# A change to a kernel

A Trainium2 kernel in Tile. Each change is traced through the code before it is run; then its result is given, and at the end why.

## The inputs

From the reference program:

~~~python
D_MODEL = 2048
BATCH = 1
SEQ = 256
DEPTH = 1
N_MIXERS = 3
GRID_W = 64
BRANCH_W = D_MODEL
NORM_EPS = 1e-6
POOL_WINDOWS = (2, 4, 8, 16)
N_POOL_GROUPS = 4
POOL_GROUP_DIM = BRANCH_W // N_POOL_GROUPS
GLA_HEADS = 4
GLA_KEY_W = D_MODEL // 2
GLA_VAL_W = BRANCH_W
GLA_DK = GLA_KEY_W // GLA_HEADS
GLA_DV = GLA_VAL_W // GLA_HEADS
GLA_LOWRANK = 16
GLA_TAU = 16.0
GLA_CHUNK = 64
ATTN_HEAD_DIM = 128
ATTN_HEADS = BRANCH_W // ATTN_HEAD_DIM
ATTN_KV_HEADS = 4
ATTN_GROUP = ATTN_HEADS // ATTN_KV_HEADS
ATTN_Q_W = ATTN_HEADS * ATTN_HEAD_DIM
ATTN_KV_W = ATTN_KV_HEADS * ATTN_HEAD_DIM
ATTN_BLOCK = 128
ROPE_AXIS_DIM = ATTN_HEAD_DIM // 2
ROPE_THETA = 10000.0
DEPTH_2 = 2
CHUNK = 64
N_MIXERS_2 = 2
EPS = 1e-6
A_HEADS = 16
A_HEAD_DIM = 128
A_INNER = A_HEADS * A_HEAD_DIM
CONV_K = 4
B_HEADS = 16
B_HEAD_DIM = 128
B_INNER = B_HEADS * B_HEAD_DIM
LEFT_CHUNKS = 8
BAND = (LEFT_CHUNKS + 1) * CHUNK
REL_CLIP = 256
_drawn_inputs = setup_inputs
def setup_inputs(seed=0):
    out = dict(first_inputs(seed))
    for name, value in second_inputs(seed + 1).items():
        if name != "x":
            out[name + "_2"] = value
    return out
def setup_inputs(seed=0):
    import zlib
    import numpy as np
    out = dict(_drawn_inputs(seed))
    spreads = {}
    factors = {'b_mod': 3.402,
     'norm_w_2': 3.201,
     'a_out_norm_w_2': 5.351,
     'b_q_norm_w_2': 8.0,
     'b_k_norm_w_2': 8.0}
    for name, (base, spread) in spreads.items():
        noise = np.random.default_rng([zlib.crc32(name.encode()), seed]).standard_normal(out[name].shape)
        drawn = base * np.exp(spread * noise) if base else spread * noise
        out[name] = __import__('jax').numpy.asarray(drawn.astype(out[name].dtype))
    for name, factor in factors.items():
        out[name] = (out[name] * factor).astype(out[name].dtype)
    return out
~~~

## The kernel

This version passes the check below. Parts that the changes do not touch are left out, as marked.

~~~python
from collections import deque
from contextlib import ExitStack
import concourse.bass as bass
import concourse.tile as tile
from concourse import mybir
from concourse._compat import with_exitstack
F32 = mybir.dt.float32
F32R = mybir.dt.float32r
I32 = mybir.dt.int32
AF = mybir.ActivationFunctionType
ALU = mybir.AluOpType
PSUM = bass.MemoryType.PSUM
DRAM = bass.MemoryType.DRAM
T = 256
D = 2048
P = 128
NCH = D // P
EPS = 1e-6
HG = 4
NG = 4
RAW = 5
HL = 3
LD = 5
LA = 2
LEAD = 4
BUDGET = 2.5
PRI = 400
@with_exitstack
def kernel_body(
    ctx: ExitStack,
    tc: tile.TileContext,
    x, c, w_mod, b_mod, pool_w_in, pool_w_grp, pool_scale, pool_w_out, final_norm_g,
    norm_w, a_w_in, a_conv_w, a_a_log, a_dt_bias, a_out_norm_w, a_w_out,
# ... lines 34 to 36 left out
):
    nc = tc.nc
    V, S, G, TE = nc.vector, nc.scalar, nc.gpsimd, nc.tensor
    const = ctx.enter_context(tc.tile_pool(name="const", bufs=1))
    wp = ctx.enter_context(tc.tile_pool(name="wp", bufs=1))
    actp = ctx.enter_context(tc.tile_pool(name="actp", bufs=1))
    psA = ctx.enter_context(tc.tile_pool(name="psA", bufs=4, space=PSUM))
    psS = ctx.enter_context(tc.tile_pool(name="psS", bufs=3, space=PSUM))
    psT = ctx.enter_context(tc.tile_pool(name="psT", bufs=1, space=PSUM))
    drp = ctx.enter_context(tc.tile_pool(name="drp", bufs=2, space=DRAM))
    pools = [ExitStack(), ExitStack(), ExitStack()]
    def ct(shape, name, dt=F32):
        return const.tile(shape, dt, name=name)
    def small(shape=None, name="s", dt=F32):
        return psS.tile(shape or [P, 512], dt, name=name, tag="s")
    def acc(name="acc"):
        return psA.tile([P, 512], F32, name=name, tag="acc")
    def rsq(dst, src, shape, nm):
        tmp = const.tile(shape, F32, name=nm, tag=nm)
        V.tensor_scalar(dst.bitcast(I32), src.bitcast(I32), 1, None, op0=ALU.logical_shift_right)
        V.tensor_scalar(dst.bitcast(I32), dst.bitcast(I32), -1.0, float(0x5F3759DF),
                        op0=ALU.mult, op1=ALU.add)
        for _ in range(3):
            V.tensor_tensor(tmp, dst, dst, op=ALU.mult)
            V.scalar_tensor_tensor(tmp, tmp, -0.5, src, op0=ALU.mult, op1=ALU.mult)
            V.scalar_tensor_tensor(dst, tmp, 1.5, dst, op0=ALU.add, op1=ALU.mult)
    def row_bcast(dst, cols):
        ps = small()
        for m in range(2):
            TE.matmul(ps[:, m * P:(m + 1) * P], cols[:, m:m + 1].to_broadcast([P, P]), ident,
                      start=True, stop=True)
        S.copy(dst, ps[:, 0:T])
    first, second = deque(), deque()
    def pump(budget):
        while budget > 0:
            q = first if first else second
            if not q:
                return
            try:
                budget -= next(q[0])
            except StopIteration:
                q.popleft()
    def drain(q):
        while q:
            g = q.popleft()
            for _ in g:
                pass
    act_h = [None] * NCH
    act_l = [None] * NCH
    def split(k, src):
        h = actp.tile([P, T], F32R, name=f"ah{k}", tag=f"ah{k}")
        l = actp.tile([P, T], F32R, name=f"al{k}", tag=f"al{k}")
        S.copy(h, src)
        V.tensor_tensor(l, src, h, op=ALU.subtract)
        act_h[k], act_l[k] = h, l
    def mm3(o, ah, al, bh, bl, start, stop):
        TE.matmul(o, ah, bh, start=start, stop=False)
        TE.matmul(o, ah, bl, start=False, stop=False)
        TE.matmul(o, al, bh, start=False, stop=stop)
    class Half:
        def __init__(self, unit, src, kg, half):
            self.unit, self.src, self.kg, self.half = unit, src, kg, half
        def load(self):
            r0 = self.kg * 512 + self.half * 256
            self.raw = wp.tile([P, 2, 512], F32, name="raw", tag="raw", bufs=RAW)
            nc.sync.dma_start(
                self.raw, self.src[r0:r0 + 256, self.unit.c0:self.unit.c0 + 512].rearrange("(k p) f -> p k f", p=P))
        def prep(self):
            self.hi = wp.tile([P, 2, 512], F32R, name="whi", tag="whi", bufs=HL)
            self.lo = wp.tile([P, 2, 512], F32R, name="wlo", tag="wlo", bufs=HL)
            with tc.high_priority(PRI):
                S.copy(self.hi, self.raw)
                V.tensor_tensor(self.lo, self.raw, self.hi, op=ALU.subtract)
        def mult(self):
            u = self.unit
            u.begin()
            i = u.halves.index(self)
            f, l = i == 0, i == len(u.halves) - 1
            hi, lo = self.hi, self.lo
            if u.kind == "as":
                for m in range(2):
                    ms = slice(m * P, (m + 1) * P)
                    for k in range(2):
                        kk = self.kg * 4 + self.half * 2 + k
                        mm3(u.ps[m], act_h[kk][:, ms], act_l[kk][:, ms], hi[:, k], lo[:, k],
                            f and k == 0, l and k == 1 and u.close)
            else:
                for j in range(4):
                    cs = slice(j * P, (j + 1) * P)
                    for k in range(2):
                        kk = self.kg * 4 + self.half * 2 + k
                        ah, al = u.act(kk) if u.act else (act_h[kk], act_l[kk])
                        mm3(u.ps[j // 2][:, (j % 2) * T:(j % 2 + 1) * T], hi[:, k, cs], lo[:, k, cs], ah, al,
                            f and k == 0 and j % 2 == 0, l and k == 1 and j % 2 == 1)
            if u.after:
                u.after(i)
            if l:
                u.end()
    class Unit:
        def __init__(self, kind, src, c0, kgs, done, before=None, after=None, act=None, close=True):
            self.kind, self.c0, self.done, self.before, self.after = kind, c0, done, before, after
            self.act, self.close = act, close
            self.ps = None
            self.halves = [Half(self, src, kg, h) for kg in kgs for h in range(2)]
        def begin(self):
            if self.ps is None:
                if self.before:
                    self.before()
                self.ps = [acc(), acc()]
        def end(self):
            ps = self.ps
            if self.kind == "ws":
                ps = [p.rearrange("p (a t) -> p a t", a=2) for p in ps]
            first.append(self.done(ps))
    items = []
    def add(u):
        items.extend(u.halves)
    p1 = pools[0].enter_context(tc.tile_pool(name="p1", bufs=1))
    ident = ct([P, P], "ident")
    nc.sync.dma_start(ident, ident_d)
    v1r = p1.tile([P, P], F32, name="v1r")
    v2r = p1.tile([P, P], F32, name="v2r")
    v3r = p1.tile([P, P], F32, name="v3r")
    def rows(ap):
        return ap.rearrange("o (k p) -> (o k) p", p=P)
# ... lines 162 to 166 left out
    cw_rows = a_conv_w.rearrange("o t (k p) -> (o t k) p", p=P)
    nc.gpsimd.dma_start(v2r, cw_rows[0:128])
    nc.gpsimd.dma_start(v3r[0:64], cw_rows[128:192])
    nc.gpsimd.dma_start(v3r[64:65], a_out_norm_w)
    nc.gpsimd.dma_start(v3r[65:66], b_q_norm_w)
    nc.gpsimd.dma_start(v3r[66:67], b_k_norm_w)
    xtok = []
    for m in range(2):
        for hf in range(2):
            xt = wp.tile([P, D // 2], F32, name=f"xtok{m}{hf}", tag=("whi", "wlo")[m], bufs=HL)
            nc.sync.dma_start(xt, x[0, m * P:(m + 1) * P, hf * 1024:(hf + 1) * 1024])
            xtok.append(xt)
    win = p1.tile([P, 2, 4, T], F32, name="win")
    flipm = ct([P, P], "flipm")
    kle = ct([P, P], "kle")
    kgt = ct([P, P], "kgt")
    alog = ct([P, 16], "alog")
    dtb = ct([P, 16], "dtb")
# ... lines 185 to 189 left out
    nc.gpsimd.dma_start(win, win_d)
    ones = ct([P, P], "ones")
    V.memset(ones, 1.0)
    vc1 = ct([P, P], "vc1")
    pv = small()
    TE.transpose(pv[:, 0:128], v1r, ident)
    S.copy(vc1, pv[:, 0:128])
    cT = vc1[:, 0:16]
    bmT = vc1[:, 16:64]
    fgT = vc1[:, 80:96]
    nw0T = vc1[:, 96:112]
    nw1T = vc1[:, 112:128]
    csil = ct([P, 16], "csil")
    th0 = ct([P, 16], "th0")
    S.activation(th0, cT, AF.Tanh, scale=0.5)
    V.tensor_scalar(th0, th0, 0.5, 0.5, op0=ALU.mult, op1=ALU.add)
    V.tensor_tensor(csil, th0, cT, op=ALU.mult)
# ... lines 207 to 211 left out
    V.tensor_tensor(fgnw, fgT, nw0T, op=ALU.mult)
# ... lines 213 to 221 left out
    def late_constants():
        pv2 = small()
        TE.transpose(pv2[:, 0:128], v2r, ident)
        TE.transpose(pv2[:, 128:128 + 67], v3r[0:67], ident[0:67, 0:67])
        S.activation(cwh.rearrange("p a b -> p (a b)"), pv2[:, 0:192], AF.Copy, scale=0.5)
        S.activation(onwh, pv2[:, 192:193], AF.Copy, scale=0.5)
        S.copy(kwc, pv2[:, 194:195])
        V.scalar_tensor_tensor(qkw, pv2[:, 193:194], float(P) ** -0.5, kwc, op0=ALU.mult, op1=ALU.mult)
        V.tensor_copy(kgt_r, kgt)
        V.tensor_copy(ones_r, ones)
        yield 0.6
    ss = ct([P, 2, 2], "ss")
    s0 = ct([P, 2], "s0")
    r0 = ct([P, 2], "r0")
    junk = p1.tile([P, D // 2], F32, name="junk")
    for m in range(2):
        for hf in range(2):
            S.activation(junk, xtok[2 * m + hf], AF.Square, accum_out=ss[:, m, hf:hf + 1])
    V.tensor_tensor(s0, ss[:, :, 0], ss[:, :, 1], op=ALU.add)
    V.tensor_scalar(s0, s0, 1.0 / D, EPS, op0=ALU.mult, op1=ALU.add)
    rsq(r0, s0, [P, 2], "rq2")
    Rb0 = p1.tile([P, T], F32, name="Rb0")
    row_bcast(Rb0, r0)
    res = []
    xn = []
    for k2 in range(NCH // 2):
        ps = small()
        for a in range(2):
            k = 2 * k2 + a
            for m in range(2):
                kc = (k % 8) * P
                TE.transpose(ps[:, a * T + m * P:a * T + (m + 1) * P],
                             xtok[2 * m + k // 8][:, kc:kc + P], ident)
        for a in range(2):
            k = 2 * k2 + a
            r = actp.tile([P, T], F32, name=f"res{k}", tag=f"res{k}")
            S.copy(r, ps[:, a * T:(a + 1) * T])
            res.append(r)
            n_ = p1.tile([P, T], F32, name=f"xn{k}")
            V.tensor_tensor(n_, r, Rb0, op=ALU.mult)
            xn.append(n_)
    sc1 = ct([P, 16], "sc1")
    sh = ct([P, 16], "sh")
    gate = ct([P, 16], "gate")
    def column_sums(a, w):
        ps = small()
        for j in range(w):
            TE.matmul(ps[:, j:j + 1], a[:, j * P:(j + 1) * P], ones[:, 0:1], start=True, stop=True)
        return ps
    def modulate(q):
        def done(a):
            ps = column_sums(a, 8)
            qs = slice(4 * q, 4 * q + 4)
            V.tensor_tensor(sc1[:, qs], ps[:, 4:8], bsc1[:, qs], op=ALU.add)
            V.tensor_tensor(sh[:, qs], ps[:, 0:4], bmT[:, qs], op=ALU.add)
            for k in range(4 * q, 4 * q + 4):
                h = p1.tile([P, T], F32, name="htmp", tag="ytmp", bufs=2)
                V.tensor_scalar(h, xn[k], sc1[:, k:k + 1], sh[:, k:k + 1], op0=ALU.mult, op1=ALU.add)
                split(k, h)
        return done
    def gating(q):
        def done(a):
            ps = column_sums(a, 8)
            qs = slice(8 * q, 8 * q + 8)
            V.tensor_tensor(gate[:, qs], ps[:, 0:8], bmT[:, 32 + 8 * q:40 + 8 * q], op=ALU.add)
        return done
    class Mod:
        def __init__(self, st, kk):
            self.st, self.kk = st, kk
        def load(self):
            self.raw = wp.tile([P, 2, 512], F32, name="raw", tag="raw", bufs=RAW)
            rs = slice(self.kk * P, (self.kk + 1) * P)
            ca, cb = self.st["cols"]
            if cb == ca + 512:
                nc.sync.dma_start(self.raw, w_mod[rs, ca:ca + 1024].rearrange("p (a f) -> p a f", a=2))
            else:
                nc.sync.dma_start(
                    self.raw,
                    w_mod[rs, :].rearrange("p (a f) -> p a f", f=cb - ca)[:, ca // (cb - ca):ca // (cb - ca) + 2,
                                                                         ca % (cb - ca):ca % (cb - ca) + 512])
        def prep(self):
            raw = self.raw.rearrange("p a f -> p (a f)")
            if self.kk == 0:
                self.st["a"] = p1.tile([P, 1024], F32, name="macc", tag="macc", bufs=2)
                V.tensor_scalar(self.st["a"], raw, csil[:, 0:1], None, op0=ALU.mult)
            else:
                V.scalar_tensor_tensor(self.st["a"], raw, csil[:, self.kk:self.kk + 1], self.st["a"],
                                       op0=ALU.mult, op1=ALU.add)
            if self.kk == NCH - 1:
                self.st["done"](self.st["a"])
        def mult(self):
            pass
    mods = []
    for q in range(4):
        st_ = {"cols": (q * 512, 2048 + q * 512), "done": modulate(q)}
        mods += [Mod(st_, kk) for kk in range(NCH)]
    for q in range(2):
        st_ = {"cols": (4096 + q * 1024, 4096 + q * 1024 + 512), "done": gating(q)}
        mods += [Mod(st_, kk) for kk in range(NCH)]
    u_sb = [[None] * 4 for _ in range(2)]
    g_sb = [[None] * 2 for _ in range(4)]
    pooled = {}
    def window(i):
        tiles = []
        for a in range(2):
            ps = small()
            for b in range(2):
                cs = slice((2 * a + b) * P, (2 * a + b + 1) * P)
                o = ps[:, b * T:(b + 1) * T]
                TE.matmul(o, u_sb[0][i][:, cs], win[:, 0, i, :], start=True, stop=False)
                TE.matmul(o[:, 120:T], u_sb[1][i][:, cs], win[:, 1, i, 120:T], start=False, stop=True)
            h = p1.tile([P, 2, T], F32R, name="plh", tag="plh", bufs=4)
            l = p1.tile([P, 2, T], F32R, name="pll", tag="pll", bufs=4)
            psv = ps.rearrange("p (b t) -> p b t", b=2)
            S.copy(h, psv)
            V.tensor_tensor(l, psv, h, op=ALU.subtract)
            tiles.append((h, l))
            yield 0.6
        pooled[i] = tiles
    def u_done(q, n):
        def done(pss):
            for m in range(2):
                if q == 0:
                    u_sb[m][n] = p1.tile([P, 512], F32, name=f"u{m}{n}")
                    S.copy(u_sb[m][n], pss[m])
                else:
                    V.tensor_tensor(u_sb[m][n], pss[m], u_sb[m][n], op=ALU.add)
                    yield 0.6
            if q == 3:
                yield from window(n)
        return done
    def g_done(q, n):
        def done(pss):
            for a in range(2):
                if q == 0:
                    g_sb[n][a] = p1.tile([P, 2, T], F32, name=f"g{n}{a}")
                    S.copy(g_sb[n][a], pss[a])
                else:
                    V.tensor_tensor(g_sb[n][a], pss[a], g_sb[n][a], op=ALU.add)
                    yield 0.6
                if q == 3:
                    gt_ = p1.tile([P, 2, T], F32, name="gth", tag="gth", bufs=2)
                    S.activation(gt_, g_sb[n][a], AF.Tanh, scale=0.5)
                    V.scalar_tensor_tensor(g_sb[n][a], gt_, 1.0, g_sb[n][a], op0=ALU.add, op1=ALU.mult)
                    yield 0.6
        return done
    def mix_done(i):
        def done(pss):
            for j in range(4):
                kk = 4 * i + j
                y = p1.tile([P, T], F32, name="ytmp", tag="ytmp", bufs=2)
                V.scalar_tensor_tensor(y, pss[j // 2][:, j % 2], psc_h[:, kk:kk + 1], g_sb[i][j // 2][:, j % 2],
                                       op0=ALU.mult, op1=ALU.mult)
                split(kk, y)
                yield 0.7
        return done
    def mix_act(i):
        def act(k):
            h, l = pooled[i][k // 2]
            return h[:, k % 2], l[:, k % 2]
        return act
    def all_first():
        drain(first)
# ... lines 385 to 391 left out
    def stats(st, k, src, rhs, start, stop):
        sq = actp.tile([P, T], F32, name="sq", tag="sq", bufs=2)
        S.activation(sq, src, AF.Square)
        n = rhs.shape[1]
        for m in range(2):
            TE.matmul(st[:, m * n:(m + 1) * n], sq[:, m * P:(m + 1) * P], rhs,
                      start=start and m == 0, stop=stop and m == 1)
    sums = {}
    def p3_done(n):
        def done(pss):
            if n == 0:
                sums[0] = psT.tile([P, 512], F32, name="st", tag="st")
            for j in range(4):
                k = 4 * n + j
                V.scalar_tensor_tensor(res[k], pss[j // 2][:, j % 2], gate[:, k:k + 1], res[k],
                                       op0=ALU.mult, op1=ALU.add)
                stats(sums[0], k, res[k], fg2[:, k], k == 0, k == NCH - 1)
                yield 0.4
        return done
    def scaled_split(k, src, col):
        t = actp.tile([P, T], F32, name="atmp", tag="sq", bufs=2)
        V.tensor_scalar(t, src, col, None, op0=ALU.mult)
        split(k, t)
    def p3_after(i):
        if i == 0:
            drain(first)
        for k in (2 * i, 2 * i + 1):
            if k < 12:
                scaled_split(k, res[k], fgnw[:, k:k + 1])
# ... lines 421 to 440 left out
    def token_norms():
        st = sums[0]
        V.tensor_scalar(ms, st[:, 0:4].rearrange("p (m n) -> p m n", n=2), 1.0 / D, None, op0=ALU.mult)
        V.tensor_scalar(t1, ms[:, :, 0], EPS, None, op0=ALU.add)
        V.scalar_tensor_tensor(t2, t1, EPS, ms[:, :, 1], op0=ALU.mult, op1=ALU.add)
        rsq(r2, t2, [P, 2], "rq2")
        row_bcast(Rb, r2)
        rsq(r1, t1, [P, 2], "rq2")
    class Ab:
        def load(self):
            self.raw = wp.tile([P, NCH, 32], F32, name="wab", tag="raw", bufs=RAW)
            nc.sync.dma_start(self.raw, a_w_in[:, 8192:8224].rearrange("(k p) f -> p k f", p=P))
        def prep(self):
            self.hi = wp.tile([P, 608], F32R, name="wabh", tag="whi", bufs=HL)
            self.lo = wp.tile([P, 608], F32R, name="wabl", tag="wlo", bufs=HL)
            for t in (self.hi, self.lo):
                V.tensor_copy(t[:, 512:608], zpad)
            f = self.raw.rearrange("p k f -> p (k f)")
            S.copy(self.hi[:, 0:512], f)
            V.tensor_tensor(self.lo[:, 0:512], f, self.hi[:, 0:512], op=ALU.subtract)
        def mult(self):
            drain(first)
            for k in range(12, NCH):
                scaled_split(k, res[k], fgnw[:, k:k + 1])
            ps = acc()
            for k in range(NCH):
                cs = slice(k * 32, k * 32 + P)
                mm3(ps[:, 0:T], self.hi[:, cs], self.lo[:, cs], act_h[k], act_l[k], k == 0, k == NCH - 1)
            token_norms()
            first.append(self.done(ps))
        def done(self, ps):
            pools[0].close()
            wk["p"] = pools[1].enter_context(tc.tile_pool(name="wk", bufs=1))
            oraw.extend(gt([P, T], f"oraw{k}") for k in range(NCH))
            delta_setup()
            V.tensor_tensor(abT, ps[0:32, 0:T], Rb[0:32], op=ALU.mult)
            yield 0.4
            p2 = small()
            for m in range(2):
                TE.transpose(p2[:, m * 32:(m + 1) * 32], abT[:, m * P:(m + 1) * P], ident[0:32, 0:32])
            S.copy(ab, p2[:, 0:64].rearrange("p (m f) -> p m f", m=2))
            gx, ge, gz, gw, gp = gxt
            V.tensor_tensor(gx, ab[:, :, 0:16], dtb[:, None, :].to_broadcast(sh3), op=ALU.add)
            S.activation(ge, gx, AF.Abs)
            S.activation(ge, ge, AF.Exp, scale=-1.0)
            V.tensor_scalar(gw, ge, 2.0, None, op0=ALU.add)
            V.reciprocal(gw, gw)
            V.tensor_tensor(gz, ge, gw, op=ALU.mult)
            V.tensor_tensor(gw, gz, gz, op=ALU.mult)
            yield 0.5
            V.tensor_scalar(gp, gw, 1.0 / 15.0, None, op0=ALU.mult)
            for cc in (13, 11, 9, 7, 5, 3):
                V.scalar_tensor_tensor(gp, gp, 1.0 / cc, gw, op0=ALU.add, op1=ALU.mult)
            V.scalar_tensor_tensor(gp, gp, 1.0, gz, op0=ALU.add, op1=ALU.mult)
            V.tensor_scalar(gx, gx, 0.0, None, op0=ALU.max)
            V.scalar_tensor_tensor(gx, gp, 2.0, gx, op0=ALU.mult, op1=ALU.add)
            yield 1.0
            S.activation(alog, alog, AF.Exp)
            V.scalar_tensor_tensor(gd, gx, -1.0, alog[:, None, :].to_broadcast(sh3), op0=ALU.mult, op1=ALU.mult)
            V.tensor_copy(gdh, gd)
            V.tensor_tensor(gdl, gd, gdh, op=ALU.subtract)
            S.activation(beta, ab[:, :, 16:32], AF.Tanh, scale=0.5)
            V.tensor_scalar(beta, beta, 0.5, 0.5, op0=ALU.mult, op1=ALU.add)
            pge = small()
            TE.matmul(pge[:, 0:16], kgt, gd[:, 0, :], start=True, stop=True)
            S.copy(gend, pge[:, 0:16])
            yield 0.6
            second.append(decays(0))
            second.append(decays(1))
# ... lines 510 to 512 left out
    def gt(shape, name, bufs=1, dt=F32):
        return wk["p"].tile(shape, dt, name=name, tag=name, bufs=bufs)
    def delta_setup():
        wk["XT"] = gt([P, 16, P], "XTp")
        wk["PX"] = gt([P, 8, 64], "PX")
        G.memset(wk["XT"], 0.0)
        G.memset(wk["PX"], 0.0)
        wk["pre"] = [gt([P, T + 3], f"pre{i}") for i in range(4)]
        for i in range(4):
            G.memset(wk["pre"][i][:, 0:3], 0.0)
# ... lines 523 to 529 left out
    LT = {}
# ... lines 531 to 534 left out
    def decays(g):
        d = gt([P, HG, 3, P], f"dec{g % 2}")
        hs = slice(4 * g, 4 * g + 4)
        for b in range(2):
            gl = []
            for nm, src in (("h", gdh), ("l", gdl)):
                t = gt([P, HG, P], f"gl{nm}", 1, F32R)
                G.tensor_tensor(t, kle_b, src[:, b, hs].unsqueeze(2).to_broadcast([P, HG, P]), op=ALU.mult)
                gl.append(t.rearrange("p a c -> p (a c)"))
            if b == 1:
                ps = small(name="pdx")
                TE.matmul(ps, ones_r, gl[0], start=True, stop=False)
                TE.matmul(ps, ones_r, gl[1], start=False, stop=True)
                for h in range(HG):
                    S.activation(d[:, h, 1, :], ps[:, h * P:(h + 1) * P], AF.Exp,
                                 bias=gend[:, 4 * g + h:4 * g + h + 1])
                yield 0.3
            ps = small(name="pd")
            TE.matmul(ps, kgt_r, gl[0], start=True, stop=False)
            TE.matmul(ps, kgt_r, gl[1], start=False, stop=True)
            S.activation(d[:, :, 2 * b, :], ps.rearrange("p (a c) -> p a c", a=HG), AF.Exp)
            G.affine_select(out=d[:, :, 2 * b, :], in_=d[:, :, 2 * b, :], pattern=[[0, HG], [1, P]],
                            compare_op=ALU.is_ge, fill=0.0, base=0, channel_multiplier=-1)
            yield 0.3
        dec[g] = d
    def conv_silu(dst, pss, ch0):
        pres = wk["pre"]
        for j in range(HG):
            V.tensor_tensor(pres[j][:, 3:], pss[j // 2][:, j % 2], Rb, op=ALU.mult)
            yield 0.35
        for j in range(HG):
            ch = ch0 + j
            cv = gt([P, T], "cv", 2)
            S.activation(cv, pres[j][:, 0:T], AF.Copy, scale=cwh[:, 0, ch:ch + 1])
            for i in range(1, 4):
                V.scalar_tensor_tensor(cv, pres[j][:, i:i + T], cwh[:, i, ch:ch + 1], cv,
                                       op0=ALU.mult, op1=ALU.add)
            yield 1.2
            th = gt([P, T], "cth", 2)
            S.activation(th, cv, AF.Tanh)
            V.scalar_tensor_tensor(dst[:, j], th, 1.0, cv, op0=ALU.add, op1=ALU.mult)
            yield 0.35
    def k_done(g):
        def done(pss):
            if g % 2 == 0:
                LT[g // 2] = gt([P, 8, 2, P], "LT")
                M10[g // 2] = gt([P, 8, P], "M10")
                nk[g // 2] = gt([P, 2, 8], "nk", 2)
                gam[g // 2] = gt([P, 2, 8], "gam", 2)
            kT[g] = gt([P, HG, T], f"kT{g % 2}")
            yield from conv_silu(kT[g], pss, 16 + 4 * g)
            second.append(keys(g))
            if g % 2 == 1:
                second.append(inverse(g // 2))
        return done
    def keys(g):
        pr, o = g // 2, 4 * (g % 2)
        n2 = gt([P, 2, HG], "n2")
        rk = gt([P, 2, HG], "rk")
        ng = gt([P, 2, HG], "ng")
        jk = gt([P, P], "jk")
        for h in range(HG):
            ps = small(name="pkk")
            TE.matmul(ps[:, 0:T], kT[g][:, h, 0:P], kT[g][:, h, :], start=True, stop=True)
            TE.matmul(ps[:, T:T + P], kT[g][:, h, P:T], kT[g][:, h, P:T], start=True, stop=True)
            for b in range(2):
                V.scalar_tensor_tensor(jk, ps[:, 2 * b * P:(2 * b + 1) * P], 1.0, ident, op0=ALU.mult, op1=ALU.mult,
                                       accum_out=n2[:, b, h:h + 1])
            for b in range(2):
                V.tensor_tensor(LT[pr][:, o + h, b], ps[:, 2 * b * P:(2 * b + 1) * P], dec[g][:, h, 2 * b],
                                op=ALU.mult)
            V.tensor_tensor(M10[pr][:, o + h], ps[:, P:T], dec[g][:, h, 1], op=ALU.mult)
            yield 1.0
        os_ = slice(o, o + HG)
        V.tensor_scalar(n2, n2, EPS, None, op0=ALU.add)
        rsq(rk, n2, [P, 2, HG], "rq8")
        yield 1.0
        V.tensor_tensor(nk[pr][:, :, os_], n2, rk, op=ALU.mult)
        V.tensor_tensor(rk, rk, rk, op=ALU.mult)
        V.tensor_tensor(gam[pr][:, :, os_], rk, beta[:, :, 4 * g:4 * g + 4], op=ALU.mult)
        V.tensor_scalar(ng, gam[pr][:, :, os_], -1.0, None, op0=ALU.mult)
        for h in range(HG):
            for b in range(2):
                V.tensor_scalar(LT[pr][:, o + h, b], LT[pr][:, o + h, b], ng[:, b, h:h + 1], None, op0=ALU.mult)
            yield 0.4
    def inverse(pr):
        L = LT[pr]
        NB = 64
        dl = drp.tile([8, 2, 4, 32, 32], F32, name="dl", tag="dl")
        for i in range(4):
            sl = slice(32 * i, 32 * i + 32)
            nc.gpsimd.dma_start(dl[:, :, i].rearrange("h b s c -> s h b c"), L[sl, :, :, sl])
        Lf = gt([NB, 32, 32], "Lf")
        nc.gpsimd.dma_start(Lf, dl.rearrange("h b i s c -> (h b i) s c"))
        Xf = gt([NB, 32, 32], "Xf")
        tmp = gt([NB, 256], "P1")
        G.memset(Xf, 0.0)
        G.memset(Xf.rearrange("p a b -> p (a b)")[:, 0::33], 1.0)
        for j in range(31):
            n, w = 31 - j, j + 1
            tv = tmp[:, 0:n * w].rearrange("p (n w) -> p n w", w=w)
            V.tensor_tensor(tv, Lf[:, j, j + 1:].unsqueeze(2).to_broadcast([NB, n, w]),
                            Xf[:, j, 0:w].unsqueeze(1).to_broadcast([NB, n, w]), op=ALU.mult)
            V.tensor_tensor(Xf[:, j + 1:, 0:w], Xf[:, j + 1:, 0:w], tv, op=ALU.add)
            yield 0.8
        dx = drp.tile([8, 2, 4, 32, 32], F32, name="dx", tag="dx")
        nc.gpsimd.dma_start(dx.rearrange("h b i c s -> (h b i) c s"), Xf)
        Xc = gt([P, 16, 32], "Xc")
        for i in range(4):
            nc.gpsimd.dma_start(Xc[32 * i:32 * i + 32], dx[:, :, i].rearrange("h b c s -> c (h b) s"))
        XT = wk["XT"]
        LTv = L.rearrange("p h b c -> p (h b) c")
        for i in range(4):
            sl = slice(32 * i, 32 * i + 32)
            V.transpose(out=XT[sl, :, sl], in_=Xc[sl])
            yield 0.7
        for hf in range(2):
            yield from doubling(XT[:, 8 * hf:8 * hf + 8], Xc[:, 8 * hf:8 * hf + 8], LTv[:, 8 * hf:8 * hf + 8])
    def doubling(XT, Xc, LTv):
        PX = wk["PX"]
        for i in range(2):
            sl = slice(32 * i, 32 * i + 32)
            G.tensor_copy(PX[sl, :, sl], Xc[sl])
        pp = small(name="pp")
        P1 = gt([P, 8, 32], "P1")
        for a in range(2):
            s0_, s1_ = slice(64 * a, 64 * a + 32), slice(64 * a + 32, 64 * a + 64)
            for q in range(8):
                TE.matmul(pp[s1_, q * 32:q * 32 + 32], LTv[s0_, q, s1_], Xc[s0_, q], start=True, stop=True)
            S.copy(P1[s1_], pp[s1_, 0:256].rearrange("p (q c) -> p q c", q=8))
        yield 0.2
        pq = small(name="pq")
# ... lines 667 to 685 left out
    def q_done(g):
        def done(pss):
            qT[g] = gt([P, HG, T], "qT")
            yield from conv_silu(qT[g], pss, 4 * g)
            second.append(queries(g))
        return done
# ... lines 692 to 708 left out
    def v_done(g):
        def done(pss):
            vT[g] = gt([P, HG, T], "vT")
            yield from conv_silu(vT[g], pss, 32 + 4 * g)
            second.append(values(g))
        return done
    def values(g):
        rv[g] = []
        for b in range(2):
            ps = small(name="pvt")
            for h in range(HG):
                TE.transpose(ps[:, h * P:(h + 1) * P], vT[g][:, h, b * P:(b + 1) * P], ident)
            t = gt([P, HG, P], f"r{b}", 1)
            for h in range(HG):
                S.activation(t[:, h], ps[:, h * P:(h + 1) * P], AF.Copy,
                             scale=nk[g // 2][:, b, 4 * (g % 2) + h:4 * (g % 2) + h + 1])
            rv[g].append(t)
            yield 0.3
    def z_done(g):
        def done(pss):
            sz = gt([P, HG, T], "sz", 1)
            for j in range(HG):
                zt = gt([P, T], "cv", 2)
                V.tensor_tensor(zt, pss[j // 2][:, j % 2], Rb, op=ALU.mult)
                th = gt([P, T], "cth", 2)
                S.activation(th, zt, AF.Tanh, scale=0.5)
                V.scalar_tensor_tensor(sz[:, j], th, 1.0, zt, op0=ALU.add, op1=ALU.mult)
                yield 0.7
            szT[g] = sz
            second.append(solve(g))
            if g == 1:
                second.append(decays(2))
                second.append(decays(3))
        return done
    def solve(g):
        pr, o = g // 2, 4 * (g % 2)
        r, sz, QT = rv[g], szT[g], dec[g]
        XT = wk["XT"]
        w = []
        for b in range(2):
            if b == 1:
                ps = small(name="pm")
                for h in range(HG):
                    TE.matmul(ps[:, h * P:(h + 1) * P], M10[pr][:, o + h], w[0][:, h], start=True, stop=True)
                V.tensor_tensor(r[1], r[1], ps.rearrange("p (h c) -> p h c", h=HG), op=ALU.subtract)
                yield 0.6
            ps = small(name="py")
            for h in range(HG):
                TE.matmul(ps[:, h * P:(h + 1) * P], XT[:, 2 * (o + h) + b, :], r[b][:, h], start=True, stop=True)
            t = gt([P, HG, P], f"w{b}", 1)
            for h in range(HG):
                S.activation(t[:, h], ps[:, h * P:(h + 1) * P], AF.Copy, scale=gam[pr][:, b, o + h:o + h + 1])
            w.append(t)
            yield 0.3
        so = gt([P, 2, HG], "so")
        fo = gt([P, 2, HG], "fo")
        jk = gt([P, P], "jk")
        pos = []
        for b in range(2):
            ps = small(name="po")
            for h in range(HG):
                oo = ps[:, h * P:(h + 1) * P]
                if b == 0:
                    TE.matmul(oo, QT[:, h, 0], w[0][:, h], start=True, stop=True)
                else:
                    TE.matmul(oo, QT[:, h, 1], w[0][:, h], start=True, stop=False)
                    TE.matmul(oo, QT[:, h, 2], w[1][:, h], start=False, stop=True)
            ot = gt([P, HG, P], f"r{b}", 1)
            S.copy(ot, ps.rearrange("p (h c) -> p h c", h=HG))
            for h in range(HG):
                S.activation(jk, ot[:, h], AF.Square, accum_out=so[:, b, h:h + 1])
            pos.append(ot)
            yield 0.3
        V.scalar_tensor_tensor(so, so, 1.0 / P, qe[g], op0=ALU.mult, op1=ALU.add)
        rsq(fo, so, [P, 2, HG], "rq8")
        yield 1.0
        for b in range(2):
            for h in range(HG):
                S.activation(pos[b][:, h], pos[b][:, h], AF.Copy, scale=fo[:, b, h:h + 1])
        for hp in range(2):
            ps = small(name="pot")
            for h2 in range(2):
                for b in range(2):
                    TE.transpose(ps[:, h2 * T + b * P:h2 * T + (b + 1) * P], pos[b][:, 2 * hp + h2], ident)
            for h2 in range(2):
                h = 2 * hp + h2
                V.scalar_tensor_tensor(oraw[4 * g + h], ps[:, h2 * T:(h2 + 1) * T], onwh[:, 0:1], sz[:, h],
                                       op0=ALU.mult, op1=ALU.mult)
            yield 0.8
    def next_split(i):
        for k in (2 * i, 2 * i + 1):
            if k < 12:
                split(k, oraw[k])
    KGS = [0, 1, 2, 3]
    for pr in range(2):
# ... lines 804 to 809 left out
    R1b = const.tile([P, T], F32, name="R1b", tag="Rbx")
    def residual_1():
        row_bcast(R1b, r1)
        yield 0.1
        for k in range(NCH):
            V.scalar_tensor_tensor(res[k], res[k], fgT[:, k:k + 1], R1b, op0=ALU.mult, op1=ALU.mult)
            yield 0.4
    def p5a_before():
        for _ in residual_1():
            pass
    def p5a_done(n):
        def done(pss):
            for j in range(4):
                k = 4 * n + j
                V.tensor_tensor(res[k], pss[j // 2][:, j % 2], res[k], op=ALU.add)
                yield 0.4
        return done
    def p5b_before():
        drain(first)
        drain(second)
        for k in range(12, 16):
            split(k, oraw[k])
        pools[1].close()
        sums[1] = psT.tile([P, 512], F32, name="st2", tag="st")
    def p5b_done(n):
        def done(pss):
            for j in range(4):
                k = 4 * n + j
                V.tensor_tensor(res[k], pss[j // 2][:, j % 2], res[k], op=ALU.add)
                stats(sums[1], k, res[k], ones[:, 0:1], k == 0, k == NCH - 1)
                scaled_split(k, res[k], nw1T[:, k:k + 1])
                yield 0.8
        return done
# ... lines 843 to 848 left out
    Rb3 = const.tile([P, T], F32, name="Rb3", tag="Rbx")
    def att(shape, name, bufs=1, dt=F32):
        return wk["p"].tile(shape, dt, name=name, tag=name, bufs=bufs)
    def p6_before():
        drain(first)
        wk["p"] = pools[2].enter_context(tc.tile_pool(name="ap", bufs=1))
        oraw[:] = [att([P, T], f"oraw{k}") for k in range(NCH)]
    def p6_norms():
        V.tensor_scalar(e1, sums[1][:, 0:2], 1.0 / D, EPS, op0=ALU.mult, op1=ALU.add)
        rsq(r3, e1, [P, 2], "rq2")
        V.tensor_scalar(e1, e1, EPS, None, op0=ALU.mult)
        row_bcast(Rb3, r3)
    def norm_rows(pss, name):
# ... lines 862 to 879 left out
        wk[name] = outs
    def to_feat(toks, dst, scale, flip=False):
        for hp in range(2):
            ps = small(name="ptr")
# ... lines 884 to 895 left out
    def load_bias(g):
        t = att([P, HG, 384], "bias", 2)
        off = 4 * g * 513
        nc.sync.dma_start(t[:, :, 0:P], bass.AP(b_rel_rev.tensor, off + 129, [[1, P], [513, HG], [1, P]]))
        nc.sync.dma_start(t[:, :, P:384], bass.AP(b_rel_rev.tensor, off + 1, [[1, P], [513, HG], [1, T]]))
        V.memset(t[64:P, :, 64:P], -1e30)
        V.memset(t[64:P, :, 320:384], -1e30)
        biasT[g] = t
    def ak_done(g):
        def done(pss):
            if g == 0:
                p6_norms()
            load_bias(g)
            yield from norm_rows(pss, "ktok")
            kT[g] = att([P, HG, T], "kTa", 2)
            yield from to_feat(wk["ktok"], kT[g], 1.0)
        return done
    def aq_done(g):
        def done(pss):
            yield from norm_rows(pss, "qtok")
            qT[g] = att([P, HG, T], "qTa", 2)
            yield from to_feat(wk["qtok"], qT[g], qkw[:, 0:1], flip=True)
            second.append(scores(g))
        return done
    def scores(g):
        probs[g] = []
        bias = biasT[g]
# ... lines 923 to 947 left out
    def av_done(g):
        def done(pss):
            vtok[g] = []
            for m in range(2):
                t = att([P, HG, P], "vt", 4)
                S.activation(t, pss[m].rearrange("p (h c) -> p h c", h=HG), AF.Copy, scale=r3[:, m:m + 1])
                vtok[g].append(t)
                yield 0.1
        return done
    def az_done(g):
        def done(pss):
            sz = att([P, HG, T], "sza", 1)
            for j in range(HG):
                zt = att([P, T], "zta", 2)
                V.scalar_tensor_tensor(zt, pss[j // 2][:, j % 2], 0.5, Rb3, op0=ALU.mult, op1=ALU.mult)
                th = att([P, T], "tha", 2)
                S.activation(th, zt, AF.Tanh)
                V.scalar_tensor_tensor(sz[:, j], th, 1.0, zt, op0=ALU.add, op1=ALU.mult)
                yield 0.8
            szT[g] = sz
            second.append(mix_values(g))
# ... lines 969 to 983 left out
    def p7a_after(u):
        def after(i):
            if i == len(u.halves) - 1:
                for m in range(2):
                    for j in range(4):
                        TE.matmul(u.ps[m][:, j * P:(j + 1) * P], res[u.c0 // P + j][:, m * P:(m + 1) * P], ident,
                                  start=False, stop=j == 3)
        return after
    def p7a_done(n):
        def done(pss):
            for m in range(2):
                t = att([P, 512], f"part{n}{m}")
                S.copy(t, pss[m])
                part[n, m] = t
                yield 0.1
        return done
    def p7b_before():
        drain(first)
        drain(second)
        for k in range(12, 16):
            split(k, oraw[k])
    def p7b_done(n):
        def done(pss):
            for m in range(2):
                t = part[n, m]
                V.tensor_tensor(t, pss[m], t, op=ALU.add)
                nc.sync.dma_start(out[0, m * P:(m + 1) * P, n * 512:(n + 1) * 512], t)
                yield 0.6
        return done
    for n in range(4):
        u = Unit("as", b_w_out, n * 512, [0, 1, 2], p7a_done(n), close=False)
        u.after = p7a_after(u)
        add(u)
    for n in range(4):
        add(Unit("as", b_w_out, n * 512, [3], p7b_done(n), before=p7b_before if n == 0 else None))
    lead = NCH + LEAD
    order = mods[:lead]
    rest = mods[lead:]
    for it in items:
        order.append(it)
        if rest:
            order.append(rest.pop(0))
    second.append(late_constants())
    n = len(order)
    for i in range(n + LA):
        if i < n:
            if i == 0:
                for j in range(min(LD, n)):
                    order[j].load()
            elif i + LD - 1 < n:
                order[i + LD - 1].load()
            order[i].prep()
        if i >= LA:
            it = order[i - LA]
            it.mult()
            if not isinstance(it, Mod):
                pump(BUDGET)
    drain(first)
    drain(second)
    pools[2].close()
_INS = ['x', 'c', 'w_mod', 'b_mod', 'pool_w_in', 'pool_w_grp', 'pool_scale', 'pool_w_out', 'final_norm_g',
        'norm_w_2', 'a_w_in_2', 'a_conv_w_2', 'a_a_log_2', 'a_dt_bias_2', 'a_out_norm_w_2', 'a_w_out_2',
        'b_w_in_2', 'b_q_norm_w_2', 'b_k_norm_w_2', 'b_rel_bias_2', 'b_w_out_2']
_LEAD = {'w_mod', 'pool_w_in', 'pool_w_grp', 'pool_w_out', 'a_w_in_2', 'a_w_out_2', 'b_w_in_2', 'b_w_out_2',
         'b_rel_bias_2'}
def _constants(np):
    ident = np.eye(P, dtype=np.float32)
    win = np.zeros((4, T, T), np.float32)
    for i, w in enumerate((2, 4, 8, 16)):
# ... lines 1053 to 1056 left out
    win = np.ascontiguousarray(win.reshape(4, 2, P, T).transpose(2, 1, 0, 3))
    kk = np.arange(P)
    kle = (kk[:, None] <= kk[None, :]).astype(np.float32)
    kgt = (kk[:, None] > kk[None, :]).astype(np.float32)
    return {'ident': ident, 'flip': np.ascontiguousarray(ident[::-1]), 'win': win, 'kle': kle, 'kgt': kgt}
def _build(inputs):
    import numpy as np
    import concourse.bacc as bacc
    nc = bacc.Bacc("TRN2", target_bir_lowering=False, num_devices=1)
    arrays, args = {}, []
    def put(name, a):
        arrays[f"in_{name}_dram"] = a
        args.append(nc.dram_tensor(f"in_{name}_dram", a.shape, mybir.dt.from_np(a.dtype), kind="ExternalInput").ap())
# ... lines 1070 to 1078 left out
    args.append(nc.dram_tensor("out_0_dram", (1, T, D), F32, kind="ExternalOutput").ap())
    with tile.TileContext(nc, schedule_with_timeline_sim=True) as tc:
        kernel_body(tc, *args)
    return nc, arrays
def kernel(**inputs):
    from concourse.bass_utils import run_bass_kernel_spmd as _run
    nc, arrays = _build(inputs)
    r = _run(nc, [arrays], core_ids=[0])
    return r.results[0]["out_0_dram"]
~~~

## The check

Each version is built for the chip and then run in the instruction-level simulator with its race detector on. The run must end, and the outputs must be finite and agree with the reference within bounds. A version can fail by a data race, a semaphore race, a deadlock, NaN or inf, wrong values, a read of memory that it has not written, or a refusal by the build. The simulator fills memory that was never written with NaN and refuses most reads of bytes that still belong to an earlier tile. Tile gives a tile its slot at its first write; tiles of one tag take their slots in the order in which the code first writes them, while other ready work may be reordered; a deadlock over slots is found when the kernel is built.

## Change 1, to the kernel above

~~~diff
--- before.py
+++ after.py
@@ -24,6 +24,10 @@
 LA = 2
 LEAD = 4
 BUDGET = 2.5
+BUDGET3 = 1.0
+MPE = 8
+GATE = 24
+XAT = 6
 PRI = 400
 @with_exitstack
 def kernel_body(
@@ -66,16 +70,20 @@
             TE.matmul(ps[:, m * P:(m + 1) * P], cols[:, m:m + 1].to_broadcast([P, P]), ident,
                       start=True, stop=True)
         S.copy(dst, ps[:, 0:T])
-    first, second = deque(), deque()
-    def pump(budget):
+    first, second, third = deque(), deque(), deque()
+    def spend(budget, *queues):
         while budget > 0:
-            q = first if first else second
-            if not q:
-                return
+            q = next((q for q in queues if q), None)
+            if q is None:
+                return budget
             try:
                 budget -= next(q[0])
             except StopIteration:
                 q.popleft()
+        return 0
+    def pump():
+        left = spend(BUDGET3, third)
+        spend(BUDGET + left, first, second)
     def drain(q):
         while q:
             g = q.popleft()
@@ -170,12 +178,6 @@
     nc.gpsimd.dma_start(v3r[64:65], a_out_norm_w)
     nc.gpsimd.dma_start(v3r[65:66], b_q_norm_w)
     nc.gpsimd.dma_start(v3r[66:67], b_k_norm_w)
-    xtok = []
-    for m in range(2):
-        for hf in range(2):
-            xt = wp.tile([P, D // 2], F32, name=f"xtok{m}{hf}", tag=("whi", "wlo")[m], bufs=HL)
-            nc.sync.dma_start(xt, x[0, m * P:(m + 1) * P, hf * 1024:(hf + 1) * 1024])
-            xtok.append(xt)
     win = p1.tile([P, 2, 4, T], F32, name="win")
     flipm = ct([P, P], "flipm")
     kle = ct([P, P], "kle")
@@ -234,54 +236,69 @@
     s0 = ct([P, 2], "s0")
     r0 = ct([P, 2], "r0")
     junk = p1.tile([P, D // 2], F32, name="junk")
-    for m in range(2):
-        for hf in range(2):
-            S.activation(junk, xtok[2 * m + hf], AF.Square, accum_out=ss[:, m, hf:hf + 1])
-    V.tensor_tensor(s0, ss[:, :, 0], ss[:, :, 1], op=ALU.add)
-    V.tensor_scalar(s0, s0, 1.0 / D, EPS, op0=ALU.mult, op1=ALU.add)
-    rsq(r0, s0, [P, 2], "rq2")
-    Rb0 = p1.tile([P, T], F32, name="Rb0")
-    row_bcast(Rb0, r0)
     res = []
     xn = []
-    for k2 in range(NCH // 2):
-        ps = small()
-        for a in range(2):
-            k = 2 * k2 + a
+    class Input:
+        def load(self):
+            self.x = []
             for m in range(2):
-                kc = (k % 8) * P
-                TE.transpose(ps[:, a * T + m * P:a * T + (m + 1) * P],
-                             xtok[2 * m + k // 8][:, kc:kc + P], ident)
-        for a in range(2):
-            k = 2 * k2 + a
-            r = actp.tile([P, T], F32, name=f"res{k}", tag=f"res{k}")
-            S.copy(r, ps[:, a * T:(a + 1) * T])
-            res.append(r)
-            n_ = p1.tile([P, T], F32, name=f"xn{k}")
-            V.tensor_tensor(n_, r, Rb0, op=ALU.mult)
-            xn.append(n_)
+                for hf in range(2):
+                    xt = wp.tile([P, D // 2], F32, name=f"xtok{m}{hf}", tag=("whi", "wlo")[m], bufs=HL)
+                    nc.sync.dma_start(xt, x[0, m * P:(m + 1) * P, hf * 1024:(hf + 1) * 1024])
+                    self.x.append(xt)
+        def mult(self):
+            pass
+        def prep(self):
+            xtok = self.x
+            for m in range(2):
+                for hf in range(2):
+                    S.activation(junk, xtok[2 * m + hf], AF.Square, accum_out=ss[:, m, hf:hf + 1])
+            V.tensor_tensor(s0, ss[:, :, 0], ss[:, :, 1], op=ALU.add)
+            V.tensor_scalar(s0, s0, 1.0 / D, EPS, op0=ALU.mult, op1=ALU.add)
+            rsq(r0, s0, [P, 2], "rq2")
+            Rb0 = p1.tile([P, T], F32, name="Rb0")
+            row_bcast(Rb0, r0)
+            for k2 in range(NCH // 2):
+                ps = small()
+                for a in range(2):
+                    k = 2 * k2 + a
+                    for m in range(2):
+                        kc = (k % 8) * P
+                        TE.transpose(ps[:, a * T + m * P:a * T + (m + 1) * P],
+                                     xtok[2 * m + k // 8][:, kc:kc + P], ident)
+                for a in range(2):
+                    k = 2 * k2 + a
+                    r = actp.tile([P, T], F32, name=f"res{k}", tag=f"res{k}")
+                    S.copy(r, ps[:, a * T:(a + 1) * T])
+                    res.append(r)
+                    n_ = p1.tile([P, T], F32, name=f"xn{k}")
+                    V.tensor_tensor(n_, r, Rb0, op=ALU.mult)
+                    xn.append(n_)
     sc1 = ct([P, 16], "sc1")
     sh = ct([P, 16], "sh")
     gate = ct([P, 16], "gate")
-    def column_sums(a, w):
-        ps = small()
-        for j in range(w):
-            TE.matmul(ps[:, j:j + 1], a[:, j * P:(j + 1) * P], ones[:, 0:1], start=True, stop=True)
+    def column_sums(st):
+        a, ps = st["a"], st.get("ps")
+        begun = ps is not None
+        if not begun:
+            ps = small()
+        for j in range(8):
+            TE.matmul(ps[:, j:j + 1], a[:, j * P:(j + 1) * P], ones[:, 0:1], start=not begun and j == 0, stop=j == 7)
         return ps
     def modulate(q):
         def done(a):
-            ps = column_sums(a, 8)
+            ps = column_sums(a)
             qs = slice(4 * q, 4 * q + 4)
             V.tensor_tensor(sc1[:, qs], ps[:, 4:8], bsc1[:, qs], op=ALU.add)
             V.tensor_tensor(sh[:, qs], ps[:, 0:4], bmT[:, qs], op=ALU.add)
             for k in range(4 * q, 4 * q + 4):
                 h = p1.tile([P, T], F32, name="htmp", tag="ytmp", bufs=2)
-                V.tensor_scalar(h, xn[k], sc1[:, k:k + 1], sh[:, k:k + 1], op0=ALU.mult, op1=ALU.add)
+                S.activation(h, xn[k], AF.Identity, bias=sh[:, k:k + 1], scale=sc1[:, k:k + 1])
                 split(k, h)
         return done
     def gating(q):
         def done(a):
-            ps = column_sums(a, 8)
+            ps = column_sums(a)
             qs = slice(8 * q, 8 * q + 8)
             V.tensor_tensor(gate[:, qs], ps[:, 0:8], bmT[:, 32 + 8 * q:40 + 8 * q], op=ALU.add)
         return done
@@ -301,22 +318,28 @@
                                                                          ca % (cb - ca):ca % (cb - ca) + 512])
         def prep(self):
             raw = self.raw.rearrange("p a f -> p (a f)")
-            if self.kk == 0:
+            if self.kk % 2 == 1 and self.kk < self.st["pe"]:
+                if "ps" not in self.st:
+                    self.st["ps"] = psT.tile([P, 512], F32, name="pm", tag="st")
+                for j in range(8):
+                    TE.matmul(self.st["ps"][:, j:j + 1], raw[:, j * P:(j + 1) * P], csil[:, self.kk:self.kk + 1],
+                              start=self.kk == 1 and j == 0, stop=False)
+            elif self.kk == 0:
                 self.st["a"] = p1.tile([P, 1024], F32, name="macc", tag="macc", bufs=2)
                 V.tensor_scalar(self.st["a"], raw, csil[:, 0:1], None, op0=ALU.mult)
             else:
                 V.scalar_tensor_tensor(self.st["a"], raw, csil[:, self.kk:self.kk + 1], self.st["a"],
                                        op0=ALU.mult, op1=ALU.add)
             if self.kk == NCH - 1:
-                self.st["done"](self.st["a"])
+                self.st["done"](self.st)
         def mult(self):
             pass
     mods = []
     for q in range(4):
-        st_ = {"cols": (q * 512, 2048 + q * 512), "done": modulate(q)}
+        st_ = {"cols": (q * 512, 2048 + q * 512), "done": modulate(q), "pe": MPE if q == 0 else 0}
         mods += [Mod(st_, kk) for kk in range(NCH)]
     for q in range(2):
-        st_ = {"cols": (4096 + q * 1024, 4096 + q * 1024 + 512), "done": gating(q)}
+        st_ = {"cols": (4096 + q * 1024, 4096 + q * 1024 + 512), "done": gating(q), "pe": 0}
         mods += [Mod(st_, kk) for kk in range(NCH)]
     u_sb = [[None] * 4 for _ in range(2)]
     g_sb = [[None] * 2 for _ in range(4)]
@@ -585,7 +608,7 @@
             yield from conv_silu(kT[g], pss, 16 + 4 * g)
             second.append(keys(g))
             if g % 2 == 1:
-                second.append(inverse(g // 2))
+                third.append(inverse(g // 2))
         return done
     def keys(g):
         pr, o = g // 2, 4 * (g % 2)
@@ -615,8 +638,8 @@
         V.tensor_scalar(ng, gam[pr][:, :, os_], -1.0, None, op0=ALU.mult)
         for h in range(HG):
             for b in range(2):
-                V.tensor_scalar(LT[pr][:, o + h, b], LT[pr][:, o + h, b], ng[:, b, h:h + 1], None, op0=ALU.mult)
-            yield 0.4
+                S.activation(LT[pr][:, o + h, b], LT[pr][:, o + h, b], AF.Copy, scale=ng[:, b, h:h + 1])
+            yield 0.1
     def inverse(pr):
         L = LT[pr]
         NB = 64
@@ -636,7 +659,7 @@
             V.tensor_tensor(tv, Lf[:, j, j + 1:].unsqueeze(2).to_broadcast([NB, n, w]),
                             Xf[:, j, 0:w].unsqueeze(1).to_broadcast([NB, n, w]), op=ALU.mult)
             V.tensor_tensor(Xf[:, j + 1:, 0:w], Xf[:, j + 1:, 0:w], tv, op=ALU.add)
-            yield 0.8
+            yield 0.5
         dx = drp.tile([8, 2, 4, 32, 32], F32, name="dx", tag="dx")
         nc.gpsimd.dma_start(dx.rearrange("h b i c s -> (h b i) c s"), Xf)
         Xc = gt([P, 16, 32], "Xc")
@@ -741,6 +764,7 @@
                 second.append(decays(3))
         return done
     def solve(g):
+        drain(third)
         pr, o = g // 2, 4 * (g % 2)
         r, sz, QT = rv[g], szT[g], dec[g]
         XT = wk["XT"]
@@ -1016,13 +1040,17 @@
         add(u)
     for n in range(4):
         add(Unit("as", b_w_out, n * 512, [3], p7b_done(n), before=p7b_before if n == 0 else None))
+    scale_shift, gates = mods[:4 * NCH], mods[4 * NCH:]
     lead = NCH + LEAD
-    order = mods[:lead]
-    rest = mods[lead:]
-    for it in items:
+    order = scale_shift[:lead]
+    order.insert(XAT, Input())
+    rest = scale_shift[lead:]
+    for i, it in enumerate(items):
         order.append(it)
         if rest:
             order.append(rest.pop(0))
+        elif gates and i >= 4 * NCH - GATE:
+            order.append(gates.pop(0))
     second.append(late_constants())
     n = len(order)
     for i in range(n + LA):
@@ -1036,8 +1064,8 @@
         if i >= LA:
             it = order[i - LA]
             it.mult()
-            if not isinstance(it, Mod):
-                pump(BUDGET)
+            if not isinstance(it, (Mod, Input)):
+                pump()
     drain(first)
     drain(second)
     pools[2].close()
~~~

### Trace

1. Hunks in diff order.
- Constants: `BUDGET3`, `MPE`, `GATE`, `XAT`.
- A third deque and `spend`; `pump()` serves `third` first, then `first`/`second`.
- The `xtok` loads leave the preamble for `Input.load` (tags whi/wlo). Squares, `rsq`, `Rb0`, transposes, `res` and `xn` move into `Input.prep`.
- `column_sums` takes the state and may continue a bank already begun; start is set on j=0 only.
- `modulate` computes `h` on ScalarE.
- `Mod.prep` sends odd kk below `pe` to TensorE, into a psT tile of tag "st".
- `inverse` is queued on `third` instead of `second`.
- The final scaling in `keys` moves to ScalarE; its yield becomes 0.1.
- The yield in `inverse` becomes 0.5.
- `solve` drains `third` on entry.
- `Input` is inserted at order[6]; the pump guard excludes `Input`.

2. Is `Input` early enough? `order.insert(XAT, Input())` puts it at index 6. Loads run at `order[i + LD - 1]`, so `Input.load` runs at i=2 and its prep at i=6. The first reader of `xn` is `modulate(0)`, called by kk=15. That Mod sat at index 15 and now sits at 16, after 6, so `xn[0..3]` exist. `res` is filled by index 6 and first read in the p3 phase. The tiles `xtok` take two whi and two wlo slots of HL=3, written before any Half: `lead = NCH + LEAD` keeps items past index 20. That closes on the index arithmetic.

3. Does the split of the modulation sums hold? For q=0, `pe`=8, so kk=1,3,5,7 go to TensorE and 0,2,4,6,8..15 to the macc tile; together that is all 16. `start=self.kk == 1 and j == 0` clears the bank's bits once. For kk=1, j=1..7 write columns whose bits are clear, so they overwrite; kk=3,5,7 find them set and add. The Trainium skill's PSUM page states this rule: a matmul without the first flag adds where the bit is set and overwrites where it is clear. `column_sums` then uses `start=not begun and j == 0`, False when begun, so the macc sums are added. For q>0, j=0 clears and j=1..7 overwrite. Operands: `raw[:, j*P:(j+1)*P]` is 128 by 128 fp32 and `csil[:, kk:kk+1]` is 128 by 1, giving 128 by 1 in PSUM. These are legal shapes. No other group writes that bank while it is open, since `sums[0]` takes tag "st" only at p3 and psT has one slot. Sound.

4. `S.activation(h, xn[k], AF.Identity, bias=sh..., scale=sc1...)` computes scale*in+bias with [128,1] pointers, which ScalarE takes. It equals the former mult/add. Similarly `AF.Copy` with `scale=ng[:, b, h:h+1]` multiplies by the same per-partition column in place. No arithmetic difference beyond rounding.

5. Are the gates ready before `p3_done`? `rest` has 64-20 = 44 mods, used at items 0..43. From item 44 on (above 64-24 = 40) one gate mod per item goes in, 32 of them, to item 75. With 64 halves in the u/g units and 8 in the mix units (the unit-list lines are left out; the counts follow from the `q`, `n` and `i` arguments), p3 would begin near item 72 and its first unit would end near 79. On those counts gates finish first. The unseen list keeps this from being exact.

6. Now the queues. `k_done(g)` ends:
`second.append(keys(g))`
`if g % 2 == 1: third.append(inverse(g // 2))`.
Formerly both were in `second`, a FIFO, so all of `keys(1)` was emitted before `inverse(0)`. Now `pump` runs `left = spend(BUDGET3, third)` before it touches `second`. The question is whether `keys(1)` can be complete when `inverse(0)` first resumes.

7. Costs. `conv_silu` yields 4×0.35 + 4×(1.2+0.35) = 7.6. With `third` empty, `spend(1.0, third)` returns 1.0, so the other queues get 3.5 per pump. First pump on `k_done(1)`: 1.4, then 2.6, 2.95, 4.15; it stops. Second pump: 0.35, 1.2, 0.35, 1.2, 0.35 sums to 3.45, leaving 0.05. The next resume ends the generator, appending both `keys(1)` and `inverse(0)`.

8. What does `keys(1)` get with 0.05 left? If `second` holds nothing older, one resume: head h=0 of g=1, so `LT[0][:, 4, 0:2]` is written, then the yield of 1.0 ends the pump. `keys(1)` costs 4×1.0 + 1.0 + 4×0.1 = 5.4 in yields. Overshoot is allowed, so a pump keeps resuming while the budget is positive; 3.5 buys at most four yields of 1.0 (1.0, 2.0, 3.0, 4.0). So in no pump can it reach its rescaling, whatever remainder it starts with. Should a unit call `drain(first)` instead, nothing of `keys(1)` would run at all before the next pump.

9. The next pump: `third` is non-empty, budget 1.0. `inverse(0)` starts: `L = LT[pr]`, then for i=0..3
`nc.gpsimd.dma_start(dl[:, :, i].rearrange("h b s c -> s h b c"), L[sl, :, :, sl])`.
The slice covers all 8 heads and both b. Heads 0..3 come from `keys(0)`. Heads 5, 6, 7 have no writer emitted yet: the first write of them is `V.tensor_tensor(LT[pr][:, o + h, b], ...)` with o=4 in `keys(1)`, h=1..3. Head 4 is unscaled, its factor `ng` not yet computed.

10. Could Tile reorder the DMA behind those writes? Its dependencies are recorded in traced order, so a read traced before a write becomes a write-after-read: `keys(1)` waits on the DMA. Nothing supplies the missing producer. Does `drain(third)` in `solve` help? It only forces the end of `inverse`; it does not delay its start.

11. What do the bytes hold? `LT` is in the "wk" pool, opened after `pools[0].close()`, so the range for heads 5..7 is either memory of the closed p1 tiles or never written. For pr=0 the tag LT has had no earlier tile. Either way the DMA reads bytes not written under this tile, and the read itself is the first event; NaN spreading through `Lf` and `Xf` would only follow it. The unprinted lines 804 to 809 could shift when units run, but `keys(1)` and `inverse(0)` are appended together and `third` is always served first.

12. For pr=1 the same order would recur, with `LT` in a reused slot. The other new accesses, the "st" bank and the whi/wlo slots, were consistent.

13. Weighing: the only fault found is the queue inversion. It arises while the program is traced, so it holds on every schedule. The build has no evident reason to refuse: LT has a first write from `keys(0)`, and slots are free. The forecast is a stop at the first `dl` DMA, on a read of unwritten or stale bytes of LT heads 5..7; wrong values or NaN would be the fallback symptoms.

Verdict before the run: it reads memory that it has not written, or goes out of bounds (chance of passing: 4 in 100).

### Result

The version read memory that it had not written, or went out of bounds.

~~~text
RuntimeError: Attempt to read data for sbuf tensor LT_4518 (id: 783) accessed memory that's potentially conflicting with
  - u12_587 (line 368, id: 168)
  - u03_633 (line 368, id: 177)
~~~

## Trying a fix

Step 9 found it: `inverse(0)` copies all heads before `keys(1)` writes heads 5 to 7. LT_4518 (id: 783) is that source; u12_587 (id: 168) and u03_633 (id: 177), both from line 368, are step 11's closed `p1` tiles. `keys` must itself queue `inverse`.

~~~diff
--- before.py
+++ after.py
@@ -608,6 +608,4 @@
             yield from conv_silu(kT[g], pss, 16 + 4 * g)
             second.append(keys(g))
-            if g % 2 == 1:
-                third.append(inverse(g // 2))
         return done
     def keys(g):
@@ -641,4 +639,6 @@
                 S.activation(LT[pr][:, o + h, b], LT[pr][:, o + h, b], AF.Copy, scale=ng[:, b, h:h + 1])
             yield 0.1
+        if g % 2 == 1:
+            third.append(inverse(pr))
     def inverse(pr):
         L = LT[pr]
~~~

Every write and rescaling of a pair's `LT` now precedes `inverse`. In `second`, `keys(3)` likely follows `solve(1)`, so `inverse(1)` cannot overwrite the shared `XT` early, and `solve` still drains `third` first. The remaining risk is `inverse` interleaving with `queries` and `values`, partly unprinted, over tags or PSUM slots. The failed version already built with similar interleaving, which makes that risk small. Chance of passing: 88 in 100.

The patched version passed the check.

The run confirms that the patched version passes; it was not run on a chip. The patch cures the fault for both pairs and keeps `inverse` on `third`, giving up only the premature start. "`keys` must itself queue `inverse`" is too strong: emitting the rest of `keys` before `inverse` reads would also do. The forecast's order of `keys(3)` and `solve(1)` was a guess at left-out lines, marked likely.

## Why change 1 failed

A read depends only on writers emitted before it, and generators are emitted in queue order. `pump` serves `third` before `first` and `second`, so FIFO order no longer holds `inverse` back until `keys` ends. In the kernel before change 1 both shared `second`, a FIFO, which put all of `keys` first.

A chip would meet the fault too: the code emits the DMA ahead of the writes, so it would take old bytes for the missing heads (not run).

The trace in hindsight. The forecast before the first run was right. Steps 8 and 9 decided it, and they hold: `keys(1)` cannot finish before `inverse(0)` starts.

Step 5 rested on the left-out unit list and said so. The exact heads missing in step 9 rest on step 8's condition that `second` holds nothing older; otherwise more heads are missing. The message settles step 11's doubt: the bytes it refused belong to earlier tiles. Steps 2 to 4 are supported by the patched version, which keeps those changes and passes, though no run tested them alone. One clause of step 2 is false: `res` is not first read in the p3 phase, since `Input.prep` itself reads each `r` in `V.tensor_tensor(n_, r, Rb0, op=ALU.mult)`. That read follows the write of `r`, so the step's conclusion stands.

To carry over. When a generator moves to another queue, check that every write it depends on, which its old FIFO queue put first, is still emitted before the read that needs it. Appending it at the end of its last producer gives that order.
